# A change to a kernel

A Trainium2 kernel in Tile for eight cores. Each change is traced through the code before it is run; then its result is given, and at the end why.

## The inputs

From the reference program:

~~~python
D_MODEL = 1024
BATCH = 1
SEQ = 1024
DEPTH = 2
N_MIXERS = 2
N_META = 16
N_HEADS = 8
HEAD_DIM = D_MODEL // (2 * N_HEADS)
V_DIM = 2 * HEAD_DIM
CONV_WIDTH = 3
CONV_GROUPS = 8
D_FF = 4 * D_MODEL
Q_BLOCK = 128
RMS_EPS = 1e-6
N_ATTN_LAYERS = (DEPTH + 1) // 2
N_CONV_LAYERS = DEPTH // 2
kernel_name = 'hybrid_diffattn_shortconv_sqrelu_trunk'
_drawn_inputs = setup_float32
def setup_float32(seed: int = 0) -> dict:
    key = jax.random.key(0)
    ks = jax.random.split(key, 10)
    x = jax.random.normal(ks[0], (BATCH, SEQ, D_MODEL), jnp.float32)
    meta_tokens = jax.random.normal(ks[1], (N_META, D_MODEL), jnp.float32)
    norm_g = 1.0 + 0.05 * jax.random.normal(ks[2], (DEPTH, 4, D_MODEL), jnp.float32)
    w_in = jax.random.normal(ks[3], (DEPTH, D_MODEL, 3 * D_MODEL), jnp.float32) * D_MODEL ** -0.5
    w_out = jax.random.normal(ks[4], (DEPTH, D_MODEL, D_MODEL), jnp.float32) * D_MODEL ** -0.5
    lambda_params = 0.1 * jax.random.normal(ks[5], (N_ATTN_LAYERS, 4, HEAD_DIM), jnp.float32)
    subln_g = 1.0 + 0.05 * jax.random.normal(ks[6], (N_ATTN_LAYERS, V_DIM), jnp.float32)
    conv_w = jax.random.normal(ks[7], (N_CONV_LAYERS, CONV_WIDTH, D_MODEL), jnp.float32) * CONV_WIDTH ** -0.5
    w_up = jax.random.normal(ks[8], (DEPTH, D_MODEL, D_FF), jnp.float32) * D_MODEL ** -0.5
    w_down = jax.random.normal(ks[9], (DEPTH, D_FF, D_MODEL), jnp.float32) * D_FF ** -0.5
    return {'x': x, 'meta_tokens': meta_tokens, 'norm_g': norm_g, 'w_in': w_in, 'w_out': w_out,
            'lambda_params': lambda_params, 'subln_g': subln_g, 'conv_w': conv_w,
            'w_up': w_up, 'w_down': w_down}
def setup_float32(seed=0):
    import zlib
    import numpy as np
    out = dict(_drawn_inputs(seed))
    spreads = {}
    factors = {}
    for name, (base, spread) in spreads.items():
        noise = np.random.default_rng([zlib.crc32(name.encode()), seed]).standard_normal(out[name].shape)
        drawn = base * np.exp(spread * noise) if base else spread * noise
        out[name] = __import__('jax').numpy.asarray(drawn.astype(out[name].dtype))
    for name, factor in factors.items():
        out[name] = (out[name] * factor).astype(out[name].dtype)
    return out
def setup_inputs():
    return {k: jnp.asarray(v).astype(jnp.bfloat16) for k, v in setup_float32(0).items()}
~~~

## The kernel

This version passes the check below.

~~~python
import ml_dtypes
import numpy as np
import concourse.bass as bass
from concourse import mybir
from concourse.libnrt import CoreAddress, get_dma_mask_from_physical, logical_to_physical_core_id
F32 = mybir.dt.float32
BF = mybir.dt.bfloat16
ALU = mybir.AluOpType
ACTF = mybir.ActivationFunctionType
AX = mybir.AxisListType.X
GROUPS = [list(range(8))]
L = 1040
D = 1024
NB = 128
EPS = 1e-6
LAM0 = 0.8 - 0.6
T = 130
NBUF = 14
NPRE = 12
def sdma(a, b):
    return get_dma_mask_from_physical(logical_to_physical_core_id(a, 0), logical_to_physical_core_id(b, 0))
def input_shard_spec():
    return {}
def _consts():
    bf = ml_dtypes.bfloat16
    i = np.arange(128)
    ident = np.eye(128, dtype=np.float32)
    mq = np.where(i[None, :] > i[:, None], -1e30, 0.0)
    mt = mq.T
    ones = np.full((128, 128), 1.0 / D)
    m0 = np.where(i[:, None] >= 16, -1e30, 0.0) * np.ones((1, 128))
    cst = np.stack([ident, mq, mt, ones, m0], axis=1).astype(bf)
    pos = np.arange(L)
    hi, lo = (pos // 8) * 8, pos % 8
    kb = np.zeros((8, 33, L), np.float32)
    qb = np.zeros((8, 33, L), np.float32)
    for h in range(8):
        s = 2.0 ** -(h + 1)
        kb[h, 0], kb[h, 1], kb[h, 2], kb[h, 3], kb[h, 32] = s * hi, s * lo, 1, 1, 1
        qb[h, 0], qb[h, 1], qb[h, 2], qb[h, 3] = 1, 1, -s * hi, -s * lo
    sel = np.zeros((8, 16, 2), np.float32)
    for r in range(8):
        sel[r, 2 * r, 0] = sel[r, 2 * r + 1, 1] = 1
    return cst, kb.astype(bf), qb.astype(bf), sel.astype(bf)
def kernel(tc, ins, outs):
    nc = tc.nc
    V, A, G, PE, SP = nc.vector, nc.scalar, nc.gpsimd, nc.tensor, nc.sync
    x = ins["x"][0]
    meta, norm_g, w_in, w_out = ins["meta_tokens"], ins["norm_g"], ins["w_in"], ins["w_out"]
    w_up, w_down = ins["w_up"], ins["w_down"]
    out = outs[0][0]
    cst_np, kb_np, qb_np, sel_np = _consts()
    cst_d = nc.inline_tensor(cst_np, name="cst")
    kb_d = nc.inline_tensor(kb_np, name="kbias")
    qb_d = nc.inline_tensor(qb_np, name="qbias")
    sel_d = nc.inline_tensor(sel_np, name="selh")
    def mm(o, lhsT, rhs, start, stop):
        return PE.matmul(o, lhsT, rhs, start=start, stop=stop, skip_group_check=True)
    A.preload_act_table_set("natural_log_exp_and_others")
    def rsqrt(o, i, scale=1.0, bias=0.0):
        A.activation(o, i, ACTF.Ln, bias=bias, scale=scale)
        A.activation(o, o, ACTF.Exp, scale=-0.5)
    pers = tc.sbuf_pool(name="pers", bufs=1)
    wpool = tc.sbuf_pool(name="wpool", bufs=NBUF)
    with pers as sb, wpool as wp:
        specs = []
        def add(src):
            specs.append(src)
            return len(specs) - 1
        c_out0 = [add(w_out[0, kh * 512:(kh + 1) * 512, :].rearrange("(k p) d -> p k d", p=128)) for kh in range(2)]
        c_mlp = [[], []]
        def add_mlp(l):
            for c in range(8):
                u = add(w_up[l, :, c * 512:(c + 1) * 512].rearrange("(k p) f -> p k f", p=128))
                d = add(w_down[l, c * 512:(c + 1) * 512, :].rearrange("(k p) d -> p k d", p=128))
                c_mlp[l].append((u, d))
        add_mlp(0)
        c_in1 = []
        for half in range(2):
            c_in1.append([add(w_in[1, :, j * 1024 + half * 512: j * 1024 + half * 512 + 512].rearrange("(k p) f -> p k f", p=128)) for j in range(3)])
        c_out1 = [add(w_out[1, kh * 512:(kh + 1) * 512, :].rearrange("(k p) d -> p k d", p=128)) for kh in range(2)]
        add_mlp(1)
        wtiles = {}
        def load(i, after=None):
            if i >= len(specs) or i in wtiles:
                return
            src = specs[i]
            t = wp.tile([128, src.shape[1], src.shape[2]], BF, name="wchunk")
            d = SP.dma_start(out=t[:], in_=src)
            if after is not None:
                tc.add_manual_dep(d.ins, after.ins.name, mybir.DependencyInfo(mybir.DependencyClass.Sync, mybir.DependencyReason.DATA), reason="behind the exchange")
            wtiles[i] = t
        def done(i):
            load(i + NBUF)
        xm = sb.tile([16, D], BF, name="xm")
        cst = sb.tile([128, 5, 128], BF, name="cst_sb")
        A.dma_start(out=cst[:], in_=cst_d[:])
        A.dma_start(out=xm[:], in_=meta[:, :])
        ident, mq, mt, ones, m0 = (cst[:, i, :] for i in range(5))
        gv = sb.tile([128, 128], BF, name="gv")
        A.dma_start(out=gv[0:64, :], in_=norm_g.rearrange("l n (k p) -> (l n k) p", p=128))
        A.dma_start(out=gv[64:88, :], in_=ins["conv_w"].rearrange("l w (k p) -> (l w k) p", p=128))
        A.dma_start(out=gv[88:89, :], in_=ins["subln_g"][:, :])
        lamv = sb.tile([128, 4, 64], BF, name="lamv")
        A.dma_start(out=lamv[:], in_=ins["lambda_params"].rearrange("l a b -> l (a b)").to_broadcast([128, 256]).rearrange("p (a b) -> p a b", a=4))
        gfin = sb.tile([128, 1024], BF, name="gfin")
        gT = sb.tile([128, 89], F32, name="gT")
        hres = sb.tile([128, 8, T], F32, name="hres")
        osrc = sb.tile([128, 8, T], BF, name="osrc")
        odst = sb.tile([128, 8, T], BF, name="odst")
        nlam = sb.tile([128, 1], F32, name="nlam")
        epst = sb.tile([128, 1], F32, name="epst")
        V.memset(epst[:], EPS)
        wz = sb.tile([128, 128], BF, name="wz")
        V.memset(wz[:], 0.0)
        def gcol(l, n, k):
            i = (l * 4 + n) * 8 + k
            return gT[:, i:i + 1]
        def gblk(l, n, k0, k1, t):
            i = (l * 4 + n) * 8
            return gT[:, i + k0:i + k1].unsqueeze(2).to_broadcast([128, k1 - k0, t])
        with tc.sbuf_pool(name="pre", bufs=1) as pre, tc.sbuf_pool(name="pre2", bufs=3) as pre2, \
                tc.psum_pool(name="psS", bufs=2) as psS, tc.psum_pool(name="psT", bufs=2) as psT, \
                tc.psum_pool(name="psA", bufs=2) as psA, tc.psum_pool(name="psO", bufs=2) as psO:
            xbt = []
            xb = []
            for q in range(4):
                t = pre.tile([128, 2, D], BF, name=f"xb{q}")
                xbt.append(t)
                xb += [t[:, 0, :], t[:, 1, :]]
            for c in range(2):
                SP.dma_start(out=xbt[0][:, c, :], in_=x[128 * c:128 * c + 128, :])
            SP.dma_start(out=xbt[1][:], in_=x[256:512, :].rearrange("(b p) d -> p b d", p=128))
            pid = SP.partition_id()
            wqkv = pre.tile([128, 8, 3, 128], BF, name="wqkv")
            for j in range(3):
                SP.dma_start(out=wqkv[:, :, j, :], in_=w_in[0, :, bass.ds(pid * 128 + j * 1024, 128)].rearrange("(k p) c -> p k c", p=128))
            for q in range(2, 4):
                SP.dma_start(out=xbt[q][:], in_=x[256 * q:256 * q + 256, :].rearrange("(b p) d -> p b d", p=128))
            qa = pre.tile([128, 2, L], BF, name="qa")
            ka = pre.tile([128, 2, L], BF, name="ka")
            G.memset(qa[96:128, :, :], 0.0)
            G.memset(ka[96:128, :, :], 0.0)
            for c in range(2):
                SP.dma_start(out=qa[64:97, c, :], in_=qb_d[bass.ds(pid, 1), :, :].rearrange("o r l -> (o r) l"))
                SP.dma_start(out=ka[64:97, c, :], in_=kb_d[bass.ds(pid, 1), :, :].rearrange("o r l -> (o r) l"))
            xo = pre.tile([128, D], BF, name="xo")
            xh = pre.tile([16, D], BF, name="xh")
            sel = pre.tile([16, 2], BF, name="sel")
            for i in range(NPRE):
                load(i)
                if i == 2:
                    SP.dma_start(out=sel[:], in_=sel_d[bass.ds(pid, 1), :, :].rearrange("o r l -> (o r) l"))
                    SP.dma_start(out=xo[:], in_=x[bass.ds(pid * 128, 128), :])
                    SP.dma_start(out=xh[0:2, :], in_=meta[14:16, :])
                    for r in range(1, 8):
                        SP.dma_start(out=xh[2 * r:2 * r + 2, :], in_=x[128 * r - 2:128 * r, :])
                    SP.dma_start(out=gfin[:], in_=norm_g[1, 3:4, :].to_broadcast([128, 1024]))
            hT = pre.tile([128, 8, 8, 128], BF, name="hT")
            hm = pre.tile([128, 8, 16], BF, name="hm")
            v1 = pre.tile([128, 8, 130], BF, name="v1")
            G.memset(v1[:, :, 128:129], 1.0)
            vm = pre.tile([128, 130], BF, name="vm")
            G.memset(vm[:], 0.0)
            G.memset(vm[0:16, 128:129], 1.0)
            ss = pre.tile([128, 9], F32, name="ss")
            rsd = pre.tile([128, 9], F32, name="rsd")
            rbc = pre.tile([128, L], F32, name="rbc")
            rsb = pre.tile([128, 2, 9], BF, name="rsb")
            junk = pre.tile([128, D], BF, name="junk")
            def sumsq(xx, n, i):
                A.activation(junk[0:n, :], xx, ACTF.Square, accum_out=ss[0:n, i:i + 1])
            def xT(xx, n, dst):
                tp = psT.tile([128, 8, 128], BF, name="st")
                for k in range(8):
                    PE.transpose(tp[:, k, 0:n], xx[:, k * 128:(k + 1) * 128], ident[0:n, 0:n])
                V.tensor_copy(dst, tp[:, :, 0:n])
            def rstds(i0, i1):
                rsqrt(rsd[:, i0:i1], ss[:, i0:i1], scale=1.0 / D, bias=epst[:])
                V.tensor_copy(rsb[:, 0, i0:i1], rsd[:, i0:i1])
                V.tensor_tensor(rsb[:, 1, i0:i1], rsd[:, i0:i1], rsb[:, 0, i0:i1], ALU.subtract)
            def rbcast(i0, i1, n, c0):
                p = psA.tile([128, 512], F32, name="t1")
                for i in range(i0, i1):
                    for e in range(2):
                        mm(p[:, (i - i0) * 128:(i - i0) * 128 + n], rsb[0:n, e, i:i + 1].to_broadcast([n, 128]), ident[0:n, 0:n], e == 0, e == 1)
                m = (i1 - i0 - 1) * 128 + n
                A.activation(rbc[:, c0:c0 + m], p[:, 0:m], ACTF.Copy)
            def qkev(p, n, c0, dst, scale):
                for c in range(2):
                    pr = slice(64 * c, 64 * c + 64)
                    if scale == 1.0:
                        V.tensor_tensor(dst[0:64, c, c0:c0 + n], p[pr, 0:n], rbc[pr, c0:c0 + n], ALU.mult)
                    else:
                        V.scalar_tensor_tensor(dst[0:64, c, c0:c0 + n], p[pr, 0:n], scale, rbc[pr, c0:c0 + n], ALU.mult, ALU.mult)
            def qkmm(hf, j):
                p = psS.tile([128, 512], F32, name="s")
                for k in range(8):
                    mm(p[:], wqkv[:, k, j, :], hT[:, 4 * hf:4 * hf + 4, k, :], k == 0, k == 7)
                return p
            def qkproj(hf):
                for j, dst, scale in ((0, qa, 0.125), (1, ka, 1.0)):
                    qkev(qkmm(hf, j), 512, 16 + 512 * hf, dst, scale)
            def qkmeta():
                for j, dst, scale in ((0, qa, 0.125), (1, ka, 1.0)):
                    p = psA.tile([128, 16], F32, name="t1")
                    for k in range(8):
                        mm(p[:], wqkv[:, k, j, :], hm[:, k, :], k == 0, k == 7)
                    qkev(p, 16, 0, dst, scale)
            def vp1(b):
                for _ in vproj([b]):
                    pass
            def vproj(bs):
                for b in bs:
                    vp = psA.tile([128, 128], F32, name="t1")
                    if b < 0:
                        for k in range(8):
                            mm(vp[0:16, :], hm[:, k, :], wqkv[:, k, 2, :], k == 0, k == 7)
                        A.activation(vm[0:16, 0:128], vp[0:16, :], ACTF.Copy, scale=rsd[0:16, 4:5])
                        continue
                    for k in range(8):
                        mm(vp[:], hT[:, b, k, :], wqkv[:, k, 2, :], k == 0, k == 7)
                    i = b if b < 4 else b + 1
                    A.activation(v1[:, b, 0:128], vp[:], ACTF.Copy, scale=rsd[:, i:i + 1])
                    yield
            V.memset(ss[:], 1.0)
            jm = pre.tile([16, D], BF, name="jm")
            def warm(n):
                p = psO.tile([128, 128], F32, name="av")
                for _ in range(n):
                    mm(p[:], wz[:], wz[:], True, True)
            with tc.manual_schedule():
                warm(22)
                for i in range(4):
                    sumsq(xb[i], 128, i)
                    xT(xb[i], 128, hT[:, i])
                    if i == 1:
                        warm(8)
                        pt = psA.tile([128, 128], BF, name="t1")
                        PE.transpose(pt[:, 0:89], gv[0:89, :], ident[0:89, 0:89])
                        V.tensor_copy(gT[:], pt[:, 0:89])
                for k in range(8):
                    V.tensor_scalar(wqkv[:, k, 0, :], wqkv[:, k, 0, :], gcol(0, 0, k), None, ALU.mult)
                G.tensor_tensor(wqkv[:, :, 2, :], wqkv[:, :, 2, :], gblk(0, 0, 0, 8, 128), ALU.mult)
                warm(14)
                xT(xm[:], 16, hm[:])
                rstds(0, 4)
                pq = qkmm(0, 0)
                rbcast(0, 4, 128, 16)
                for k in range(8):
                    V.tensor_scalar(wqkv[:, k, 1, :], wqkv[:, k, 1, :], gcol(0, 0, k), None, ALU.mult)
                V.scalar_tensor_tensor(jm[:], xm[:], 1.0, xm[:], ALU.mult, ALU.mult, accum_out=ss[0:16, 4:5])
                rstds(4, 5)
                sumsq(xb[4], 128, 5)
                pk = qkmm(0, 1)
                qkev(pq, 512, 16, qa, 0.125)
                xT(xb[4], 128, hT[:, 4])
                sumsq(xb[5], 128, 6)
                qkev(pk, 512, 16, ka, 1.0)
                xT(xb[5], 128, hT[:, 5])
                rbcast(4, 5, 16, 0)
                vp1(-1)
                vp1(0)
                qkmeta()
                sumsq(xb[6], 128, 7)
                xT(xb[6], 128, hT[:, 6])
                vp1(1)
                vp1(2)
                sumsq(xb[7], 128, 8)
                xT(xb[7], 128, hT[:, 7])
                vp1(3)
                rstds(5, 9)
                lt = pre.tile([128, 2, 64], F32, name="lt")
                ls = pre.tile([128, 2], F32, name="ls")
                V.tensor_tensor(lt[:], lamv[:, 0:4:2, :], lamv[:, 1:4:2, :], ALU.mult)
                V.reduce_sum(ls[:], lt[:], axis=AX)
                A.activation(ls[:], ls[:], ACTF.Exp)
                V.tensor_tensor(nlam[:], ls[:, 0:1], ls[:, 1:2], ALU.subtract)
                V.tensor_scalar(nlam[:], nlam[:], LAM0, None, ALU.add)
            def maxpass(b):
                n, q0 = (128, 16 + 128 * b) if b >= 0 else (16, 0)
                q1 = q0 + n
                m = -(-q1 // 256)
                ed = [q1 * i // m for i in range(m + 1)]
                nm = pre2.tile([128, 2], BF, name="nm")
                nmx = pre2.tile([128, 2, 5], F32, name="nmx")
                for i in range(m):
                    k0, k1 = ed[i], ed[i + 1]
                    s = psS.tile([128, 2, 256], F32, name="s")
                    for c in range(2):
                        mm(s[0:n, c, 0:k1 - k0], qa[:, c, q0:q1], ka[:, c, k0:k1], True, k1 != q1)
                        if k1 == q1:
                            mm(s[0:n, c, q0 - k0:k1 - k0], ident[:, 0:n], mq[:, 0:n], False, True)
                    if m == 1:
                        V.tensor_reduce(nm[0:n, :], s[0:n, :, 0:k1 - k0], AX, ALU.max, negate=True)
                    else:
                        V.tensor_reduce(nmx[0:n, :, i:i + 1], s[0:n, :, 0:k1 - k0], AX, ALU.max, negate=True)
                    yield
                if m > 1:
                    V.tensor_reduce(nm[0:n, :], nmx[0:n, :, 0:m], AX, ALU.min)
                r = psA.tile([128, 2, 128], F32, name="t1")
                for c in range(2):
                    mm(r[:, c, 0:n], nm[0:n, c:c + 1].to_broadcast([n, 128]), ident[0:n, 0:n], True, True)
                A.activation(qa[96:97, :, q0:q1], r[96:97, :, 0:n], ACTF.Copy)
            pt_of = {}
            def softmax(b):
                if b < 0:
                    p = pre2.tile([16, 2, 16], BF, name="pTm")
                    pt_of[b] = p
                    st = psT.tile([16, 2, 16], F32, name="st")
                    for c in range(2):
                        mm(st[:, c, :], ka[:, c, 0:16], qa[:, c, 0:16], True, False)
                        mm(st[:, c, :], ident[0:16, 0:16], mt[0:16, 0:16], False, True)
                    A.activation(p[:], st[:], ACTF.Exp)
                    return
                q0 = 16 + 128 * b
                p = pre2.tile([128, 18, 128], BF, name="pT")
                pt_of[b] = p
                for j0 in range(0, b + 2, 2):
                    j1 = min(j0 + 2, b + 2)
                    st = psT.tile([128, 4, 128], F32, name="st")
                    for j in range(j0, j1):
                        k0 = 0 if j == 0 else 128 * j - 112
                        mask = m0 if (j == 0 and b == 0) else mt if j == b + 1 else None
                        for c in range(2):
                            o = st[:, (j - j0) * 2 + c, :]
                            mm(o, ka[:, c, k0:k0 + 128], qa[:, c, q0:q0 + 128], True, mask is None)
                            if mask is not None:
                                mm(o, ident, mask, False, True)
                    A.activation(p[:, 2 * j0:2 * j1, :], st[:, 0:2 * (j1 - j0), :], ACTF.Exp)
                    yield
            st_of = {}
            def av1(b):
                n = 128 if b >= 0 else 16
                p = pt_of[b]
                o = psO.tile([128, 2, 129], F32, name="av")
                for c in range(2):
                    if b < 0:
                        mm(o[0:n, c, :], p[:, c, :], vm[0:16, 0:129], True, True)
                        continue
                    mm(o[:, c, :], p[:, c, :], vm[:, 0:129], True, False)
                    for j in range(b + 1):
                        mm(o[:, c, :], p[:, 2 * j + 2 + c, :], v1[:, j, 0:129], False, j == b)
                    yield
                r = pre2.tile([128, 2], F32, name="r")
                V.reciprocal(r[0:n, :].unsqueeze(2), o[0:n, :, 128:129])
                V.tensor_tensor(r[0:n, 1:2], r[0:n, 1:2], nlam[0:n, :], ALU.mult)
                t = pre2.tile([128, 128], F32, name="t")
                A.activation(t[0:n, :], o[0:n, 1, 0:128], ACTF.Copy, scale=r[0:n, 1:2])
                yield
                ob = pre2.tile([128, 128], F32, name="ob")
                V.scalar_tensor_tensor(ob[0:n, :], o[0:n, 0, 0:128], r[0:n, 0:1], t[0:n, :], ALU.mult, ALU.subtract)
                st_of[b] = (t, ob)
            def av2(b):
                n = 128 if b >= 0 else 16
                t, ob = st_of[b]
                os_ = pre2.tile([128, 1], F32, name="os")
                A.activation(t[0:n, :], ob[0:n, :], ACTF.Square, accum_out=os_[0:n, :])
                rsqrt(os_[0:n, :], os_[0:n, :], scale=1.0 / 128, bias=epst[0:n, :])
                yield
                on = pre2.tile([128, 128], BF, name="on")
                V.tensor_scalar(on[0:n, :], ob[0:n, :], os_[0:n, :], 1.0 - LAM0, ALU.mult, ALU.mult)
                yield
                tp = psA.tile([128, 128], BF, name="t1")
                PE.transpose(tp[:, 0:n], on[0:n, :], ident[0:n, 0:n])
                yield
                if b >= 0:
                    V.tensor_scalar(osrc[:, b, 2:130], tp[:], gT[:, 88:89], None, ALU.mult)
                if b < 7:
                    V.tensor_scalar(osrc[:, b + 1, 0:2], tp[:, n - 2:n], gT[:, 88:89], None, ALU.mult)
            def run(*gens):
                gens = [iter(g) for g in gens]
                while gens:
                    for g in list(gens):
                        try:
                            next(g)
                        except StopIteration:
                            gens.remove(g)
            def qkgen():
                rbcast(5, 9, 128, 528)
                for j, dst, scale in ((0, qa, 0.125), (1, ka, 1.0)):
                    p = psO.tile([128, 512], F32, name="av")
                    for k in range(8):
                        mm(p[:], wqkv[:, k, j, :], hT[:, 4:8, k, :], k == 0, k == 7)
                        if k % 2:
                            yield
                    qkev(p, 512, 528, dst, scale)
            def resid():
                for i in range(3):
                    k0, k1 = 3 * i, min(3 * i + 3, 8)
                    pr = psS.tile([128, 3, T], F32, name="s")
                    for k in range(k0, k1):
                        mm(pr[:, k - k0, 2:T], xo[:, k * 128:(k + 1) * 128], ident, True, True)
                        mm(pr[:, k - k0, 0:2], xh[:, k * 128:(k + 1) * 128], sel[:], True, True)
                    if i == 1:
                        A.activation(hres[:, k0:k1, :], pr[:, 0:k1 - k0, :], ACTF.Copy)
                    else:
                        V.tensor_copy(hres[:, k0:k1, :], pr[:, 0:k1 - k0, :])
                    yield
            order = [0, 1, 2, 3, 7, 6, 5, 4, -1]
            side = {0: qkgen(), 3: vproj([4, 5]), 4: vproj([6, 7])}
            run(maxpass(order[0]))
            for i in range(11):
                gens = []
                if i < 9:
                    gens.append(softmax(order[i]))
                if i + 1 < 9:
                    gens.append(maxpass(order[i + 1]))
                if 1 <= i < 10:
                    gens.append(av1(order[i - 1]))
                if 2 <= i:
                    gens.append(av2(order[i - 2]))
                if i in side:
                    gens.append(side[i])
                run(*gens)
            run(resid())
        with tc.collective(replica_groups=GROUPS, shared_outs=[odst[:]], sems=1) as cc:
            (recv,) = cc.sems
            inc = cc.remote_dma_broadcast_einops(odst[:], osrc[:], remote_sem=recv, rearrange="R p S f -> S p R f")
            cc.wait_inc(recv, inc, acquire=[odst[:]])
            a2a_trig = cc.last_trigger
        for i in range(NPRE, NBUF):
            load(i, a2a_trig)
        with tc.sbuf_pool(name="post", bufs=1) as po, tc.sbuf_pool(name="post2", bufs=3) as po2, tc.sbuf_pool(name="post3", bufs=6) as po3, \
                tc.psum_pool(name="psAcc", bufs=1) as psAcc, tc.psum_pool(name="psU", bufs=4) as psU, \
                tc.psum_pool(name="psM", bufs=1) as psM:
            def accs():
                return [psAcc.tile([128, 3 if i < 2 else 2, T], F32, name=f"acc{i}") for i in range(3)]
            def acc(ts, d, n):
                return ts[d // 3][:, d % 3, 0:n]
            def meansq(src, n, name):
                ms = psM.tile([128, T], F32, name="ms")
                sq = po.tile([128, 8, T], BF, name="sq")
                for i in range(3):
                    k0, k1 = 3 * i, min(3 * i + 3, 8)
                    A.activation(sq[:, k0:k1, 0:n], src(i), ACTF.Square)
                    for k in range(k0, k1):
                        mm(ms[:, 0:n], ones, sq[:, k, 0:n], k == 0, k == 7)
                return ms
            def warm(n):
                p = psU.tile([128, T], F32, name="u")
                for _ in range(n):
                    mm(p[:, 0:128], wz[:], wz[:], True, True)
            def boundary(ts, n, l, ng, l2, ng2, e2, hold, hnew, hb):
                gg = po2.tile([128, 8], F32, name="gg")
                i1, i2 = (l * 4 + ng) * 8, (l2 * 4 + ng2) * 8
                V.tensor_tensor(gg[:], gT[:, i1:i1 + 8], gT[:, i2:i2 + 8], ALU.mult)
                hg = po.tile([128, 8, T], BF, name="hg")
                rstdb = po.tile([128, T], BF, name="rstdb")
                G.tensor_tensor(hg[:, :, 0:n], hold, gblk(l2, ng2, 0, 8, n), ALU.mult)
                mg = po.tile([128, 8, T], F32, name="mg")
                mgg = po.tile([128, 8, T], BF, name="mgg")
                rstd = po.tile([128, T], F32, name="rstd")
                ms = psM.tile([128, T], F32, name="ms")
                sq = po.tile([128, 8, T], BF, name="sq")
                rb = lambda a, b: rstd[:, 0:n].unsqueeze(1).to_broadcast([128, b - a, n])
                rbb = lambda a, b: rstdb[:, 0:n].unsqueeze(1).to_broadcast([128, b - a, n])
                blk = [(0, 3), (3, 6), (6, 8)]
                def amul(ks):
                    for k in ks:
                        A.activation(mg[:, k, 0:n], ts[k // 3][:, k % 3, 0:n], ACTF.Copy, scale=gcol(l, ng, k))
                with tc.manual_schedule(engines={mybir.EngineType.DVE, mybir.EngineType.Activation, mybir.EngineType.PE, mybir.EngineType.Pool}):
                    for i, (k0, k1) in enumerate(blk):
                        A.activation(sq[:, k0:k1, 0:n], ts[i][:, 0:k1 - k0, 0:n], ACTF.Square)
                        for k in range(k0, k1):
                            mm(ms[:, 0:n], ones, sq[:, k, 0:n], k == 0, k == 7)
                    warm(22)
                    def gmul(i):
                        k0, k1 = blk[i]
                        V.tensor_tensor(mgg[:, k0:k1, 0:n], ts[i][:, 0:k1 - k0, 0:n], gg[:, k0:k1].unsqueeze(2).to_broadcast([128, k1 - k0, n]), ALU.mult)
                    gmul(0)
                    gmul(1)
                    amul((0,))
                    if e2 is None:
                        gmul(2)
                        A.activation(rstd[:, 0:n], ms[:, 0:n], ACTF.Ln, bias=epst[:])
                    else:
                        V.tensor_tensor(rstd[:, 0:n], ms[:, 0:n], e2[:, 0:n], ALU.add)
                        A.activation(rstd[:, 0:n], rstd[:, 0:n], ACTF.Ln)
                        gmul(2)
                    A.activation(rstdb[:, 0:n], rstd[:, 0:n], ACTF.Exp, scale=-0.5)
                    A.activation(rstd[:, 0:n], rstd[:, 0:n], ACTF.Exp, scale=-0.5)
                    amul((1, 2, 3, 4, 5, 6, 7))
                    for E, k0, k1 in ((V, 0, 1), (G, 7, 8), (V, 1, 3), (V, 3, 5), (V, 5, 7)):
                        E.tensor_tensor(mgg[:, k0:k1, 0:n], mgg[:, k0:k1, 0:n], rbb(k0, k1), ALU.mult)
                        E.tensor_tensor(hb[:, k0:k1, 0:n], mgg[:, k0:k1, 0:n], hg[:, k0:k1, 0:n], ALU.add)
                    for E, k0, k1 in ((V, 0, 3), (G, 5, 8), (V, 3, 5)):
                        E.tensor_tensor(mg[:, k0:k1, 0:n], mg[:, k0:k1, 0:n], rb(k0, k1), ALU.mult)
                        E.tensor_tensor(hnew[:, k0:k1, 0:n], mg[:, k0:k1, 0:n], hold[:, k0:k1, :], ALU.add)
            def mlp_e2(h, n):
                ms = meansq(lambda i: h[:, 3 * i:min(3 * i + 3, 8), 0:n], n, "m2")
                e2 = po.tile([128, T], F32, name="e2")
                V.tensor_scalar(e2[:, 0:n], ms[:, 0:n], EPS, None, ALU.add)
                V.scalar_tensor_tensor(e2[:, 0:n], e2[:, 0:n], EPS, e2[:, 0:n], ALU.mult, ALU.mult)
                return e2
            def mlp(l, n, hb, down, side=None):
                pend, late = [], []
                for c in range(8):
                    iu, idn = c_mlp[l][c]
                    if c == 2 and side is not None:
                        side()
                    for f in range(4):
                        u = psU.tile([128, T], F32, name="u")
                        for k in range(8):
                            mm(u[:, 0:n], wtiles[iu][:, k, f * 128:(f + 1) * 128], hb[:, k, 0:n], k == 0, k == 7)
                        a2 = po3.tile([128, T], BF, name="a2")
                        ru = po2.tile([128, T], F32, name="ru")
                        A.activation(ru[:, 0:n], u[:, 0:n], ACTF.Relu)
                        V.tensor_tensor(a2[:, 0:n], ru[:, 0:n], ru[:, 0:n], ALU.mult)
                        if pend:
                            p0 = pend.pop(0)
                            down([p0], None)
                            if p0[1] == 3:
                                done(p0[3])
                        pend.append((c, f, a2, idn))
                        if c == 7 and f < 3:
                            late += pend
                            pend = []
                    done(iu)
                late += pend
                down(late, True)
                done(late[0][3])
            every = po.tile([128, 8, D], BF, name="every")
            ts = accs()
            warm(6)
            for d0, d1 in ((0, 3), (3, 6), (6, 8)):
                for h in range(8):
                    w = wtiles[c_out0[h // 4]]
                    for d in range(d0, d1):
                        mm(acc(ts, d, T), w[:, h % 4, d * 128:(d + 1) * 128], odst[:, h, :], h == 0 and d == d0, h == 7)
            for i in c_out0:
                done(i)
            h1 = po.tile([128, 8, T], F32, name="h1")
            hb = po.tile([128, 8, T], BF, name="hb")
            boundary(ts, T, 0, 1, 0, 2, None, hres[:], h1, hb)
            ts0 = accs()
            def down0(items, last):
                for d0, d1 in ((0, 3), (3, 6), (6, 8)):
                    for c, f, a2, idn in items:
                        for d in range(d0, d1):
                            mm(acc(ts0, d, T), wtiles[idn][:, f, d * 128:(d + 1) * 128], a2[:], c == 0 and f == 0 and d == d0, c == 7 and f == 3)
            late_e2 = []
            def side0():
                late_e2.append(mlp_e2(h1, T))
                G.memset(every[:, 1:8, :], 0.0)
            mlp(0, T, hb, down0, side0)
            e2 = late_e2[0]
            h2 = po.tile([128, 8, T], F32, name="h2")
            hb1 = po.tile([128, 8, T], BF, name="hb")
            boundary(ts0, T, 0, 3, 1, 0, e2, h1[:], h2, hb1)
            N1 = 128
            gy = po.tile([128, 8, N1], BF, name="gy")
            ts1 = accs()
            call = po.tile([128, 8, T], F32, name="call")
            ball = po.tile([128, 8, N1], F32, name="ball")
            rs = po.tile([128, T], F32, name="rs")
            rs2 = po.tile([128, T], F32, name="rs2")
            def gates(i):
                half, f = i // 4, i % 4
                ps = []
                for j in (1, 2, 0):
                    u = psU.tile([128, T], F32, name="u")
                    w = wtiles[c_in1[half][j]]
                    for k in range(8):
                        mm(u[:], w[:, k, f * 128:(f + 1) * 128], hb1[:, k, :], k == 0, k == 7)
                    ps.append(u)
                A.activation(call[:, i, :], ps[0][:], ACTF.Copy)
                V.tensor_tensor(call[:, i, :], call[:, i, :], ps[1][:], ALU.mult)
                A.activation(ball[:, i, :], ps[2][:, 2:T], ACTF.Copy)
                if f == 3:
                    for j in range(3):
                        done(c_in1[half][j])
            def conv(i):
                cu = po2.tile([128, T], F32, name="cu")
                V.tensor_tensor(cu[:], call[:, i, :], rs2[:], ALU.mult)
                y = po2.tile([128, N1], F32, name="y")
                cw = lambda j: gT[:, 64 + j * 8 + i:64 + j * 8 + i + 1]
                V.tensor_scalar(y[:], cu[:, 2:T], cw(2), None, ALU.mult)
                V.scalar_tensor_tensor(y[:], cu[:, 1:T - 1], cw(1), y[:], ALU.mult, ALU.add)
                V.scalar_tensor_tensor(y[:], cu[:, 0:T - 2], cw(0), y[:], ALU.mult, ALU.add)
                bg = po2.tile([128, N1], F32, name="bg")
                G.tensor_tensor(bg[:], ball[:, i, :], rs[:, 2:T], ALU.mult)
                G.tensor_tensor(gy[:, i, :], bg[:], y[:], ALU.mult)
            gates(0)
            gates(1)
            ms = meansq(lambda i: h2[:, 3 * i:min(3 * i + 3, 8), :], T, "m3")
            rsqrt(rs[:], ms[:], bias=epst[:])
            V.tensor_tensor(rs2[:], rs[:], rs[:], ALU.mult)
            conv(0)
            conv(1)
            for i in range(2, 8):
                gates(i)
                conv(i)
            for k0, k1, grp in ((0, 6, ((0, 8),)), (6, 8, ((0, 3), (3, 6), (6, 8)))):
                for d0, d1 in grp:
                    for k in range(k0, k1):
                        w = wtiles[c_out1[k // 4]]
                        for d in range(d0, d1):
                            mm(acc(ts1, d, N1), w[:, k % 4, d * 128:(d + 1) * 128], gy[:, k, :], k == 0 and d % 3 == 0, k == 7)
            for i in c_out1:
                done(i)
            h3 = po.tile([128, 8, T], F32, name="h3")
            hb2 = po.tile([128, 8, T], BF, name="hb")
            boundary(ts1, N1, 1, 1, 1, 2, None, h2[:, :, 2:T], h3, hb2)
            ht = po.tile([128, D], F32, name="ht")
            et = po.tile([128, 1], F32, name="et")
            jk = po.tile([128, D], BF, name="jk")
            def residual():
                h3b = po.tile([128, 8, N1], BF, name="h3b")
                G.tensor_copy(h3b[:], h3[:, :, 0:N1])
                hp = psU.tile([128, 8, 128], BF, name="u")
                for k in range(8):
                    PE.transpose(hp[:, k, :], h3b[:, k, :], ident)
                A.activation(ht[:].rearrange("p (k c) -> p k c", k=8), hp[:], ACTF.Copy)
                A.activation(jk[:], ht[:], ACTF.Square, accum_out=et[:])
                V.tensor_scalar(et[:], et[:], 1.0 / D, EPS, ALU.mult, ALU.add)
                V.scalar_tensor_tensor(et[:], et[:], EPS, et[:], ALU.mult, ALU.mult)
            yt = [psAcc.tile([128, 512 if i == 0 else 256], F32, name=f"acc{i}") for i in range(3)]
            ya = [yt[0][:, 0:256], yt[0][:, 256:512], yt[1][:], yt[2][:]]
            def down1(items, last):
                def part(q, its):
                    for c, f, a2, idn in its:
                        first = c == 0 and f == 0
                        if q == 0 and not last:
                            mm(yt[0][:], a2[:, 0:N1], wtiles[idn][:, f, 0:512], first, False)
                        elif q != 1 or last:
                            mm(ya[q], a2[:, 0:N1], wtiles[idn][:, f, q * 256:q * 256 + 256], first, c == 7 and f == 3)
                if last:
                    part(0, items[:-1])
                    part(1, items[:-1])
                    part(0, items[-1:])
                    part(1, items[-1:])
                    part(2, items)
                    part(3, items)
                else:
                    for q in range(4):
                        part(q, items)
            yg = po.tile([128, D], F32, name="yg")
            ob = po.tile([128, D], BF, name="ob")
            sy = po.tile([128, 4], F32, name="sy")
            rt = po.tile([128, 1], F32, name="rt")
            NP = 4
            cols = D // NP
            mlp(1, N1, hb2, down1, residual)
            with tc.collective(replica_groups=GROUPS, shared_outs=[every[:]], sems=NP) as cc:
                with tc.manual_schedule(engines={mybir.EngineType.DVE, mybir.EngineType.Activation}):
                    def sq(i):
                        A.activation(jk[:, i * 256:i * 256 + 256], ya[i], ACTF.Square, accum_out=sy[:, i:i + 1])
                    def gm(a, b, src):
                        V.tensor_tensor(yg[:, a:b], src, gfin[:, a:b], ALU.mult)
                    def fin(i):
                        sl = slice(i * cols, i * cols + cols)
                        V.scalar_tensor_tensor(ob[:, sl], yg[:, sl], rt[:], ht[:, sl], ALU.mult, ALU.add)
                    sq(0)
                    sq(1)
                    V.reduce_sum(rt[:], sy[:, 0:2], axis=AX)
                    V.tensor_scalar(rt[:], rt[:], 1.0 / D, et[:], ALU.mult, ALU.add)
                    gm(0, 256, ya[0])
                    sq(2)
                    V.scalar_tensor_tensor(rt[:], sy[:, 2:3], 1.0 / D, rt[:], ALU.mult, ALU.add)
                    sq(3)
                    gm(256, 512, ya[1])
                    A.activation(rt[:], sy[:, 3:4], ACTF.Ln, bias=rt[:], scale=1.0 / D)
                    A.activation(rt[:], rt[:], ACTF.Exp, scale=-0.5)
                    fin(0)
                    fin(1)
                    gm(512, 768, ya[2])
                    fin(2)
                    gm(768, 1024, ya[3])
                    fin(3)
                for arm in tc.SwitchCoreId([mybir.EngineType.Pool], n=128):
                    me = arm.logical % 8
                    root = arm.logical - me
                    if me:
                        dst = CoreAddress.from_physical(logical_to_physical_core_id(root, 0))
                        for i in range(NP):
                            sl = slice(i * cols, i * cols + cols)
                            cc.remote_dma(every[:, me, sl], ob[:, sl], remote_sem=cc.sems[i], pid=dst.pnc, routing_id=dst.rid, dma_engine_mask=sdma(root + me, root))
                    else:
                        cc.wait_entry_barrier(synchronizes=[])
                        for i in range(NP):
                            sl = slice(i * cols, i * cols + cols)
                            cc.wait_inc(cc.sems[i], sum(bin(sdma(root + r, root)).count("1") for r in range(1, 8)), acquire=[every[:, :, sl]])
            SP.dma_start(out=out[0:128, :], in_=ob[:])
            for i in range(NP):
                sl = slice(i * cols, i * cols + cols)
                SP.dma_start(out=out.rearrange("(r p) d -> p r d", p=128)[:, 1:8, sl], in_=every[:, 1:8, sl])
~~~

## The check

Each version is built for the chip and then run in the instruction-level simulator with its race detector on. The run must end, and the outputs must be finite and agree with the reference within bounds. A version can fail by a data race, a semaphore race, a deadlock, NaN or inf, wrong values, a read of memory that it has not written, or a refusal by the build. The simulator fills memory that was never written with NaN and refuses most reads of bytes that still belong to an earlier tile. Tile gives a tile its slot at its first write; tiles of one tag take their slots in the order in which the code first writes them, while other ready work may be reordered; a deadlock over slots is found when the kernel is built.

## Change 1, to the kernel above

~~~diff
--- before.py
+++ after.py
@@ -16,7 +16,7 @@
 LAM0 = 0.8 - 0.6
 T = 130
 NBUF = 14
-NPRE = 12
+NPRE = 13
 def sdma(a, b):
     return get_dma_mask_from_physical(logical_to_physical_core_id(a, 0), logical_to_physical_core_id(b, 0))
 def input_shard_spec():
@@ -153,8 +153,7 @@
                     SP.dma_start(out=sel[:], in_=sel_d[bass.ds(pid, 1), :, :].rearrange("o r l -> (o r) l"))
                     SP.dma_start(out=xo[:], in_=x[bass.ds(pid * 128, 128), :])
                     SP.dma_start(out=xh[0:2, :], in_=meta[14:16, :])
-                    for r in range(1, 8):
-                        SP.dma_start(out=xh[2 * r:2 * r + 2, :], in_=x[128 * r - 2:128 * r, :])
+                    SP.dma_start(out=xh[2:16, :].rearrange("(r p) d -> r p d", p=2), in_=x.rearrange("(r p) d -> r p d", p=128)[0:7, 126:128, :])
                     SP.dma_start(out=gfin[:], in_=norm_g[1, 3:4, :].to_broadcast([128, 1024]))
             hT = pre.tile([128, 8, 8, 128], BF, name="hT")
             hm = pre.tile([128, 8, 16], BF, name="hm")
@@ -359,7 +358,7 @@
                 rsqrt(os_[0:n, :], os_[0:n, :], scale=1.0 / 128, bias=epst[0:n, :])
                 yield
                 on = pre2.tile([128, 128], BF, name="on")
-                V.tensor_scalar(on[0:n, :], ob[0:n, :], os_[0:n, :], 1.0 - LAM0, ALU.mult, ALU.mult)
+                st_of["on"] = V.tensor_scalar(on[0:n, :], ob[0:n, :], os_[0:n, :], 1.0 - LAM0, ALU.mult, ALU.mult)
                 yield
                 tp = psA.tile([128, 128], BF, name="t1")
                 PE.transpose(tp[:, 0:n], on[0:n, :], ident[0:n, 0:n])
@@ -418,9 +417,8 @@
             (recv,) = cc.sems
             inc = cc.remote_dma_broadcast_einops(odst[:], osrc[:], remote_sem=recv, rearrange="R p S f -> S p R f")
             cc.wait_inc(recv, inc, acquire=[odst[:]])
-            a2a_trig = cc.last_trigger
         for i in range(NPRE, NBUF):
-            load(i, a2a_trig)
+            load(i, st_of["on"])
         with tc.sbuf_pool(name="post", bufs=1) as po, tc.sbuf_pool(name="post2", bufs=3) as po2, tc.sbuf_pool(name="post3", bufs=6) as po3, \
                 tc.psum_pool(name="psAcc", bufs=1) as psAcc, tc.psum_pool(name="psU", bufs=4) as psU, \
                 tc.psum_pool(name="psM", bufs=1) as psM:
@@ -681,7 +679,8 @@
                         for i in range(NP):
                             sl = slice(i * cols, i * cols + cols)
                             cc.wait_inc(cc.sems[i], sum(bin(sdma(root + r, root)).count("1") for r in range(1, 8)), acquire=[every[:, :, sl]])
-            SP.dma_start(out=out[0:128, :], in_=ob[:])
+            for i in range(2):
+                A.dma_start(out=out[0:128, i * 512:i * 512 + 512], in_=ob[:, i * 512:i * 512 + 512])
             for i in range(NP):
                 sl = slice(i * cols, i * cols + cols)
                 SP.dma_start(out=out.rearrange("(r p) d -> p r d", p=128)[:, 1:8, sl], in_=every[:, 1:8, sl])
~~~

### Trace

1. The hunks, in order.
 - `NPRE = 13`: weight chunk 12 moves into the first load loop; the second loop now runs only i = 13.
 - The `xh` fill: seven DMAs into `xh[2 * r:2 * r + 2, :]` become one DMA into `xh[2:16, :].rearrange("(r p) d -> r p d", p=2)`.
 - `av2`: the instruction that writes `on` is stored under `st_of["on"]`.
 - The exchange: `a2a_trig` goes, and chunk 13 is tied to `st_of["on"]`.
 - The output: one SP store of `ob` becomes two ACT stores of 512 columns each.

2. `NPRE`. The specs number 2 (`c_out0`), 16 (`add_mlp(0)`), 6, 2 and 16, which makes 42. Chunk 12 is index 10 of the first MLP, the `u` of c = 5, so its shape is [128, 8, 512] bf16, 8 KiB per partition. `wpool` has `bufs=NBUF`, 14 slots of one tag. Chunks 0 to 12 take 13 slots and chunk 13 takes the last, so neither waits for a release. The first reuse is chunk 14, through `done(0)`, which calls `load(14)` after the first projection. The pool's size does not depend on `NPRE`. `load` skips indices already in `wtiles`, so no chunk is loaded twice.

3. The manual dependency. Is `st_of["on"]` set, and could a key collide? Block keys are -1 and 0 to 7, so the string is separate, and `t, ob = st_of[b]` still reads only block keys. The loop runs i = 0 to 10 and `av2(order[i - 2])` starts at i = 2. The last trip, i = 10, runs `av2(-1)`, and `run` exhausts it, so the entry holds that block's VectorE instruction.

4. Can chunk 13 on SP now deadlock? Its wait is for a VectorE instruction whose inputs come from `ob`, `os_` and earlier work. The SP loads on which those rest (`xbt`, `wqkv`, `qa`, `ka`) are written ahead of chunk 13. Later SP loads are not needed by it. Slot 14 is empty, so no older reader has to finish. The removed dependency only delayed the load until after the exchange was triggered; the bytes of a fresh weight slot have no reader or writer in the exchange. `a2a_trig` had no other use. That place closes on the free slot.

5. The output stores. `fin(0)` and `fin(1)` write `ob` columns 0:512, `fin(2)` and `fin(3)` write 512:1024. Store 0 reads 0:512 and store 1 reads 512:1024, so Tile has a read-after-write edge from each pair. The Trainium skill's DMA page counts a DMA issued from ACT as HWDGE, so a plain copy is legal there. The remote DMAs also only read `ob`. DRAM rows 0:128 are disjoint from the rows 128:1024 that the SP stores write through `[:, 1:8, sl]`. The new ACT instructions follow the manual region, and nothing later on ACT feeds VectorE. No race and no cycle appears.

6. The `xh` source. `x.rearrange("(r p) d -> r p d", p=128)[0:7, 126:128, :]` names rows 128r+126 and 128r+127 for r = 0 to 6. The old code read 128r-2 and 128r-1 for r = 1 to 7. For old r = 1 these are 126, 127; for r = 4 they are 510, 511; for r = 7 they are 894, 895. The new trips r = 0, 3, 6 give the same rows, and the shapes are 7 × 2 × 1024 on both sides.

7. The `xh` destination. `xh` is [16, 1024] bf16, one row being 1024 elements. After the rearrangement, [step, count] is [2 rows, 7], [1 row, 2], [1, 1024]. The middle dimension steps one whole partition and is not the leading one. Is that legal on the SBUF side? The Trainium skill's DMA page states that such a pattern builds but mis-addresses: the DGE takes the partition from dim 0 only, and later steps run inside that partition's row.

8. By that rule, r = 0 starts at partition 2: its first block fills partition 2, and its second goes to element 1024 of partition 2, past the end of the 2 KiB `xh` row. For r = 3 the start is partition 8, and for r = 6 it is partition 14. Partitions 3, 5, 7, 9, 11, 13 and 15 get nothing, and seven 2 KiB runs land in the memory beside `xh`. The two outer dimensions could be merged into 14 partitions of step 1, but no printed line does this.

9. Who else writes those partitions? Only `xh[0:2, :]` from `meta` remains. `resid` then runs `mm(pr[:, k - k0, 0:2], xh[:, k * 128:(k + 1) * 128], sel[:], True, True)` over all 16 partitions. The odd rows from 3 up would be unwritten and NaN, and even a zero in `sel` does not cancel NaN. The same page exempts a destination walked through a DGE shape register; the printed code shows no such register.

10. Weighing. The weight loads, the dependency and the output stores close on the lines named. The one remaining fault is the `xh` destination, met before `resid`: a write past the tile's row, then a read of unwritten partitions. The doubt is whether the pattern is merged or indexed flat, in which case the bytes would be right. On the stated rule, the forecast is an out-of-bounds write or unwritten read.

Verdict before the run: it reads memory that it has not written, or goes out of bounds (chance of passing: 42 in 100).

### Result

The version read memory that it had not written, or went out of bounds.

~~~text
concourse.bass_interp.WorkerFailure: Worker process crashed during simulation: 1 (exit code 1), 2 (exit code 1), 3 (exit code 1), 4 (exit code 1), 5 (exit code 1), 6 (exit code 1), 7 (exit code 1), 8 (exit code 1)
Worker 1 raised ValueError: xh_163: access pattern [[2048, 7], [1, 2048]] at element offset 2048, with 2-byte elements, spans bytes [0, 4096) of each partition, counted from the tensor's first byte there, but the tensor's bytes there are [0, 2048). On trn2 a run past the end does not wrap into the next partition: it lands on whatever is allocated after the tensor in the same one. Keep the access inside the tensor, or allocate one tensor that covers the whole range
(The other workers' errors are in this exception's `raised`, and on stderr.)
~~~

## Trying a fix

Steps 7 and 8 found it: in `xh_163`, [2048, 7] is the two-partition step and [1, 2048] is p merged with d, 4096 bytes against a 2048-byte row. Each DMA must write one row per partition; grouping `xh` by row parity permits that, with `sel` matched.

~~~diff
--- before.py
+++ after.py
@@ -41,5 +41,5 @@
     sel = np.zeros((8, 16, 2), np.float32)
     for r in range(8):
-        sel[r, 2 * r, 0] = sel[r, 2 * r + 1, 1] = 1
+        sel[r, r, 0] = sel[r, 8 + r, 1] = 1
     return cst, kb.astype(bf), qb.astype(bf), sel.astype(bf)
 def kernel(tc, ins, outs):
@@ -153,6 +153,7 @@
                     SP.dma_start(out=sel[:], in_=sel_d[bass.ds(pid, 1), :, :].rearrange("o r l -> (o r) l"))
                     SP.dma_start(out=xo[:], in_=x[bass.ds(pid * 128, 128), :])
-                    SP.dma_start(out=xh[0:2, :], in_=meta[14:16, :])
-                    SP.dma_start(out=xh[2:16, :].rearrange("(r p) d -> r p d", p=2), in_=x.rearrange("(r p) d -> r p d", p=128)[0:7, 126:128, :])
+                    for e in range(2):
+                        SP.dma_start(out=xh[8 * e:8 * e + 1, :], in_=meta[14 + e:15 + e, :])
+                        SP.dma_start(out=xh[8 * e + 1:8 * e + 8, :], in_=x.rearrange("(r p) d -> r p d", p=128)[0:7, 126 + e, :])
                     SP.dma_start(out=gfin[:], in_=norm_g[1, 3:4, :].to_broadcast([128, 1024]))
             hT = pre.tile([128, 8, 8, 128], BF, name="hT")
~~~

Four DMAs write partitions 0, 1 to 7, 8 and 9 to 15, each 1024 elements wide, so all 16 rows are filled and none is overrun. Core r now selects rows r and 8 + r: x rows 128r-2 and 128r-1, or meta 14 and 15 on core 0. Space is unchanged. The remaining risk is a fault in the moved weight loads or the ACT stores that the crash hid. Chance of passing: 90 in 100.

The patched version passed the check.

The run confirms that the regrouped `xh` and `sel` agree with the reference, in the simulator only, since the patched version was not run on a chip. The patch cures the fault and adds no ordering. It gives up part of the merge: two DMAs fill the fourteen `x` rows instead of one, and the `meta` fill splits in two. The other hunks passed together; no run tested each alone.

## Why change 1 failed

The deciding rule is stated by the message and by the Trainium skill's DMA page: an SBUF-side pattern takes its partitions from dim 0 alone, and a run past the row's end does not wrap. Before the change, each of the seven DMAs wrote `xh[2 * r:2 * r + 2, :]`, whose dim 0 was the partition and whose later dimension stayed inside the row.

A chip would go wrong as well: that page reports such patterns, measured on trn2, as running with the data in unrelated SBUF bytes. This kernel on a chip: not run.

The trace in hindsight. Steps 7 and 8 decided it, and both hold. The result settles step 10's doubt whether the pattern "is merged or indexed flat": the two inner dimensions were joined, and the access was not read as moving to another partition. Of step 10's two outcomes, the out-of-bounds write came first; the read of unwritten odd rows in step 9 was not reached. The patched version does not have that second fault, since rows 0, 1 to 7, 8 and 9 to 15 are all written.

To carry over. When a DMA's SBUF side, source or destination, is a rearranged pattern, check that only dim 0 of that pattern steps partitions and that the later dimensions stay inside one partition's row. The exception is a destination walked through a DGE shape register, which may step partitions in later dimensions.
